# A change to a kernel

A Trainium2 kernel in raw Bass. Each change is traced through the code before it is run; then its result is given, and at the end why.

## The inputs

From the reference program:

~~~python
D_MODEL = 1024
BATCH = 1
SEQ = 2048
DEPTH = 1
DEC_BATCH = 8
DEC_SEQ = 8
PAST_LEN = 8192
PAGE_SIZE = 128
A_HEADS = 8
A_HEAD_DIM = 64
D_A = A_HEADS * A_HEAD_DIM
Q_BLOCK = 128
FORGET_BIAS = 3.0
B_HEADS = 4
B_KEY_DIM = 64
B_VAL_DIM = 128
D_BK = B_HEADS * B_KEY_DIM
D_B = B_HEADS * B_VAL_DIM
GLA_LOW_RANK = 16
GLA_TAU = 16.0
GLA_CHUNK = 64
D_C = D_MODEL // 2
CONV_W = 3
N_BRANCH = 3
EPS = 1e-6
SPLIT_SIZES = (D_A, D_A, D_A, A_HEADS, D_A,
               D_BK, D_BK, D_B, GLA_LOW_RANK, D_B,
               D_C, D_C, D_C, D_C,
               N_BRANCH * D_MODEL)
N_IN = sum(SPLIT_SIZES)
kernel_name = 'hybrid_fox_gla_shortconv_decode_step'
_drawn_inputs = setup_inputs
def setup_inputs(seed: int = 0) -> dict:
    key = jax.random.key(seed)
    ks = jax.random.split(key, 24)
    f32 = jnp.float32
    n_pages = PAST_LEN // PAGE_SIZE
    n_used = DEC_BATCH * n_pages
    n_pool = (n_used * 5) // 4
    def nrm(k, shape, s):
        return jax.random.normal(k, shape, f32) * s
    x_prompt = nrm(ks[0], (BATCH, SEQ, D_MODEL), 1.0)
    x_sample = nrm(ks[1], (DEC_BATCH, DEC_SEQ, D_MODEL), 1.0)
    cache_k = nrm(ks[2], (DEPTH, n_pool, PAGE_SIZE, A_HEADS, A_HEAD_DIM), 1.0)
    cache_v = nrm(ks[3], (DEPTH, n_pool, PAGE_SIZE, A_HEADS, A_HEAD_DIM), 1.0)
    cache_logf = jax.nn.log_sigmoid(FORGET_BIAS + nrm(ks[4], (DEPTH, n_pool, PAGE_SIZE, A_HEADS), 1.0))
    state_gla = nrm(ks[5], (DEPTH, DEC_BATCH, B_HEADS, B_KEY_DIM, B_VAL_DIM), 0.5)
    state_conv = nrm(ks[6], (DEPTH, DEC_BATCH, CONV_W - 1, D_C), 1.0)
    page_table = jax.random.permutation(ks[7], n_pool)[:n_used].reshape(DEC_BATCH, n_pages).astype(jnp.int32)
    g_norm = 1.0 + nrm(ks[8], (DEPTH, D_MODEL), 0.05)
    w_in = nrm(ks[9], (DEPTH, D_MODEL, N_IN), D_MODEL ** -0.5)
    b_forget = FORGET_BIAS + nrm(ks[10], (DEPTH, A_HEADS), 0.1)
    w_gla_up = nrm(ks[11], (DEPTH, GLA_LOW_RANK, D_BK), GLA_LOW_RANK ** -0.5)
    b_gla = nrm(ks[12], (DEPTH, D_BK), 0.01)
    g_gla = 1.0 + nrm(ks[13], (DEPTH, D_B), 0.05)
    conv_w = nrm(ks[14], (DEPTH, CONV_W, D_C), CONV_W ** -0.5)
    w_branch_a = nrm(ks[15], (DEPTH, D_A, D_MODEL), D_A ** -0.5)
    w_branch_b = nrm(ks[16], (DEPTH, D_B, D_MODEL), D_B ** -0.5)
    w_branch_c = nrm(ks[17], (DEPTH, D_C, D_MODEL), D_C ** -0.5)
    w_out = nrm(ks[18], (DEPTH, D_MODEL, D_MODEL), D_MODEL ** -0.5)
    g_final = 1.0 + nrm(ks[19], (D_MODEL,), 0.05)
    return {'x_prompt': x_prompt, 'x_sample': x_sample,
            'cache_k': cache_k, 'cache_v': cache_v, 'cache_logf': cache_logf,
            'state_gla': state_gla, 'state_conv': state_conv, 'page_table': page_table,
            'g_norm': g_norm, 'w_in': w_in, 'b_forget': b_forget, 'w_gla_up': w_gla_up,
            'b_gla': b_gla, 'g_gla': g_gla, 'conv_w': conv_w, 'w_branch_a': w_branch_a,
            'w_branch_b': w_branch_b, 'w_branch_c': w_branch_c, 'w_out': w_out, 'g_final': g_final}
def setup_inputs(seed=0):
    import zlib
    import numpy as np
    out = dict(_drawn_inputs(seed))
    spreads = {}
    factors = {'cache_logf': 5.088, 'b_gla': 8.0, 'g_gla': 3.897}
    for name, (base, spread) in spreads.items():
        noise = np.random.default_rng([zlib.crc32(name.encode()), seed]).standard_normal(out[name].shape)
        drawn = base * np.exp(spread * noise) if base else spread * noise
        out[name] = __import__('jax').numpy.asarray(drawn.astype(out[name].dtype))
    for name, factor in factors.items():
        out[name] = (out[name] * factor).astype(out[name].dtype)
    return out
~~~

## The kernel

This version passes the check below. Parts that the changes do not touch are left out, as marked.

~~~python
from contextlib import ExitStack
import concourse.bass as bass
from concourse import mybir
from concourse.alu_op_type import AluOpType as ALU
ACT = mybir.ActivationFunctionType
AX = mybir.AxisListType
F32 = mybir.dt.float32
F32R = mybir.dt.float32r
BF16 = mybir.dt.bfloat16
I32 = mybir.dt.int32
P = 128
D_MODEL = 1024
KC = D_MODEL // P
SEQ, DEC_BATCH, DEC_SEQ = 2048, 8, 8
PAST_LEN, PAGE = 8192, 128
# ... lines 16 to 19 left out
D_A = HEADS * HEAD_DIM
B_HEADS, B_KEY, B_VAL = 4, 64, 128
D_BK, D_B = B_HEADS * B_KEY, B_HEADS * B_VAL
LOW_RANK, GLA_TAU = 16, 16.0
D_C = D_MODEL // 2
CONV_W = 3
EPS = 1e-6
SAMPLE = DEC_BATCH * DEC_SEQ
PROMPT_TILES = SEQ // P
TILES = PROMPT_TILES + 1
ROWS = TILES * P
BLK = 512
Z_QA, Z_KA, Z_VA, Z_GA, Z_QKB, Z_VB, Z_GB, Z_XC, Z_BC, Z_CC, Z_GC, Z_MG = range(12)
# ... lines 33 to 35 left out
class Pool:
# ... lines 37 to 43 left out
    def sb(self, name, shape, dt=F32):
        return self.stack.enter_context(self.nc.sbuf_tensor(f"{self.phase}_{name}", shape, dt))
    def ps(self, name, shape, dt=F32):
        return self.stack.enter_context(self.nc.psum_tensor(f"{self.phase}_{name}", shape, dt))
    def sem(self, name):
        self.used.append(self.nc.alloc_semaphore(f"{self.phase}_{name}"))
        return self.used[-1]
    def sems(self, name, n):
        return [self.sem(f"{name}{i}") for i in range(n)]
class Arena:
    RING, W_RAW = 3, 6
    WORDS = 9 * D_MODEL
    def __init__(self, nc, stack):
        m = Pool(nc, stack, "arena")
        self.ident = m.sb("ident", [P, P])
        G = DEC_BATCH * CHUNKS
        def overlay(*tiles):
            with ExitStack() as own:
                return [own.enter_context(nc.sbuf_tensor(f"arena_{name}", shape, dt)) for name, shape, dt in tiles]
# ... lines 63 to 81 left out
        operands, mg2, mg1, mg0, self.h_hi, self.h_lo = overlay(
            ("operands", [P, 2, 2, 2, BLK], F32), *((f"mg{i}", [P, D_MODEL], F32) for i in (2, 1, 0)),
            *((name, [P, 2, D_A // P, P], F32R) for name in ("h_hi", "h_lo")))
        self.in_a, self.in_b = operands[:, :, 0], operands[:, :, 1]
        self.mg = [mg0[:], mg1[:], mg2[:]]
# ... lines 87 to 92 left out
        self.a_loaded, self.b_loaded, self.w_loaded = m.sem("a_loaded"), m.sem("b_loaded"), m.sems("w_loaded", D_A // P)
class Shared:
    def __init__(self, nc, stack, ring):
        m = Pool(nc, stack, "shared")
        aug = HEAD_DIM + 3
        def overlay(*tiles):
            with ExitStack() as own:
                return [own.enter_context(nc.sbuf_tensor(f"shared_{name}", shape, F32)) for name, shape in tiles]
# ... lines 101 to 119 left out
def project(nc, arena, x_all, g_norm, w_main, w_tail, h_ops, z, tail_t, kv_out, g_gla, conv_w, state_conv, ext_prompt, ext_sample,
            conv_prompt, conv_sample, y_c, w_up, b_gla, state_gla, o_gla, gla_prompt, gla_sample, b_forget, logf, logf_prompt,
            logf_sample):
    HT = PROMPT_TILES // 2
# ... lines 124 to 127 left out
    W_RING, Z_RING, PS_RING, H_RING, STAGES, AUX_RING = 7, 6, 3, 4, 3, 4
    HALO = CONV_W - 1
    LAST = TILES - 1
    ORDER = list(range(HT)) + [LAST] + list(range(HT, PROMPT_TILES))
    w_view = w_main.rearrange("(k p) (b n) -> b k p n", p=P, n=BLK)
    UNITS = [("va", i) for i in range(TILES)]
# ... lines 134 to 138 left out
    UNIT_OF = {x: u for u, x in enumerate(UNITS)}
# ... lines 140 to 188 left out
    for j in range(len(PAIRED)):
        for f in range(PHASES):
            if (j, f) != (len(PAIRED) - 1, PHASES - 1):
                for k, tp in enumerate((2, 4, 6, 7)):
                    at = UNIT_OF["sa", j, f] if k == HK - 1 and f in (0, 4) else UNIT_OF["mm", j, f, tp]
# ... lines 194 to 201 left out
    PART = {"r11": (0, 0), "r12": (1, 0), "r21": (0, 1), "r22": (1, 1)}
# ... lines 203 to 232 left out
    CONV_STEPS = 2 * CONV_W - 1
# ... lines 234 to 243 left out
    with ExitStack() as stack:
        m = Pool(nc, stack, "prj")
        ident, gain, taps, cu, x_in, w_raw = arena.ident, arena.gain, arena.taps, arena.cu, arena.x_in, arena.w_raw
# ... lines 247 to 269 left out
        with ExitStack() as first:
# ... lines 271 to 276 left out
            junk = early.sb("junk", [P, D_MODEL], BF16)
# ... lines 278 to 306 left out
        t_ps = m.ps("t_ps", [P, 2, BLK])
# ... lines 308 to 315 left out
        x_loaded = m.sems("x_loaded", 2)
        squared, logged, rstd_ready = m.sem("squared"), m.sem("logged"), m.sem("rstd_ready")
        x_ready, summed, turned = m.sem("x_ready"), m.sem("summed"), m.sem("turned")
        hi_ready, lo_ready = m.sem("hi_ready"), m.sem("lo_ready")
# ... lines 320 to 400 left out
        def rows_of(t):
            return SAMPLE if t == LAST else P
# ... lines 403 to 414 left out
        def operand_parts(i, n):
            kind = OPS[i][n][0]
            if kind == "ring":
                at = h_ring[:, ring_at(i, n) % H_RING]
# ... lines 419 to 421 left out
            at = stage[stage_at(i, n) % STAGES].bitcast(F32R)
# ... lines 423 to 429 left out
        def _(pool):
# ... lines 431 to 477 left out
            def convolve(t, step):
                r = slice(0, rows_of(t))
                at = t * CONV_STEPS
# ... lines 481 to 492 left out
            def distance(c, i):
# ... lines 494 to 498 left out
                size, at = (2 * halves[i], halves[i] - 1) if i < len(halves) else \
# ... lines 500 to 556 left out
        def _(sp):
# ... lines 558 to 566 left out
            def load_part(part, j, k):
# ... lines 568 to 583 left out
                side, rows = PART[part]
# ... lines 585 to 631 left out
            def store(u):
# ... lines 633 to 636 left out
                rows = slice(t * P, t * P + r)
# ... lines 638 to 657 left out
            def store_pads():
                sp.wait_ge(gla_filled, GLA_FILLED)
                rows = att[0:P - SAMPLE].rearrange("p h t -> p (h t)")
# ... lines 661 to 684 left out
            def gla(c, step):
                if step == -3:
                    rows = slice(c * P, (c + 1) * P)
# ... lines 688 to 995 left out
        def _(dve):
# ... lines 997 to 1082 left out
            def update(st, scale):
                for pair in range(PAIRS):
                    for hh in range(2):
                        at = (pair * 2 + hh) * B_VAL
# ... lines 1087 to 1239 left out
        def _(pe):
            pe.wait_ge(ident_ready, 1)
            def turn(i, n):
# ... lines 1243 to 1260 left out
                rows = SAMPLE if i == HT else P
# ... lines 1262 to 1264 left out
            def first_unit(i):
# ... lines 1266 to 1268 left out
                for part in range(2):
# ... lines 1270 to 1272 left out
                    for k in range(HK):
# ... lines 1274 to 1277 left out
                        if i == HT:
                            both = hs[:, part, k].rearrange("p a t -> p (a t)")
# ... lines 1280 to 1324 left out
            def sample_unit(u):
                _, j, f = UNITS[u]
                out = z_ps[:, u % PS_RING]
                for part in range(2):
                    op = (2, 0)[part] if f == 4 else part
                    for k in range(HK):
# ... lines 1331 to 1333 left out
                        both = hs[:, op, k].rearrange("p a t -> p (a t)")
                        pe.matmul(out, both, hi, start=(part == 0 and k == 0), stop=False, skip_group_check=True)
                        mm = pe.matmul(out[0:SAMPLE], hs[:, op, k, 0], lo, start=False, stop=(part == 1 and k == HK - 1),
                                       skip_group_check=True)
# ... lines 1338 to 1340 left out
            def gla(c, step):
# ... lines 1342 to 1369 left out
                elif step == 11:
# ... lines 1371 to 1373 left out
                    for h in range(B_HEADS):
                        out = o_ps[:, h * B_VAL:(h + 1) * B_VAL]
                        mm = pe.matmul(out, att[:, h], v_in[:, c % 2, h * B_VAL:(h + 1) * B_VAL], start=(h == 0), stop=False,
                                       skip_group_check=True)
                        if c < LAST:
                            mm = pe.matmul(out, q_in[:, h // 2, h % 2], state[:, h // 2], start=False, stop=True,
                                           skip_group_check=True)
# ... lines 1381 to 1441 left out
def attend_prompt(nc, arena, shared, z, kv_out, y_a, cache_logf, cache_k, cache_v, page_table, decay_past):
# ... lines 1443 to 1454 left out
    TURN_ORDER = [x for c in range(GROUPS) for x in ((0, c), (1, c))]
# ... lines 1456 to 1460 left out
    with ExitStack() as stack:
# ... lines 1462 to 1477 left out
        ident = arena.ident
# ... lines 1479 to 1492 left out
        t_ps = m.ps("t_ps", [P, 2, BLK])
# ... lines 1494 to 1706 left out
        def _(act):
# ... lines 1708 to 1713 left out
            class ScalarPart(Part):
                def turn(self, h, n):
                    is_q, c = TURN_ORDER[n]
                    hh, at = h % 2, slice(c * BLK, (c + 1) * BLK)
# ... lines 1718 to 1730 left out
                def turn_max(self, h, g):
                    at = slice(g * BLK, (g + 1) * BLK)
# ... lines 1733 to 1751 left out
        def _(dve):
            def pad(x, hh, done):
                dve.memset(x[HEAD_DIM:P, hh].bitcast(F32), 0.0).then_inc(done, 1)
            class VectorPart(Part):
# ... lines 1756 to 1767 left out
                def turn(self, h, n):
                    is_q, c = TURN_ORDER[n]
                    hh, at = h % 2, slice(c * BLK, (c + 1) * BLK)
# ... lines 1771 to 1846 left out
        def _(pe):
            class TensorPart(Part):
# ... lines 1849 to 1854 left out
                def turn(self, h, n):
# ... lines 1856 to 1868 left out
                    if before >= 0:
                        was_q, at = TURN_ORDER[before]
# ... lines 1871 to 1892 left out
                def maximum(self, h, u):
# ... lines 1894 to 1900 left out
                    end = (i + 1) * P
# ... lines 1902 to 1930 left out
                def weigh(self, s):
# ... lines 1932 to 1944 left out
                    pe.matmul(o[0:HEAD_DIM + 1], v_hi[:, hh, j], lo, start=False, stop=(n + 1 in FIN_END),
                              skip_group_check=True).then_inc(pv_done, 1)
# ... lines 1947 to 1953 left out
def attend_sample(nc, arena, shared, z, cache_k, cache_v, logf, decay_past, y_a, o_gla, branch_a):
    CP = CHUNK_PAGES
# ... lines 1956 to 1965 left out
    with ExitStack() as stack:
        m = Pool(nc, stack, "sa")
        table, k_raw, tok, ident = arena.table, arena.k_raw, arena.tok, arena.ident
# ... lines 1969 to 2012 left out
        t_ps = m.ps("t_ps", [P, 2, BLK])
# ... lines 2014 to 2039 left out
        def rows(slot):
# ... lines 2041 to 2055 left out
        def _(sp):
# ... lines 2057 to 2087 left out
            sp.dma_start(arena.in_a[:, 0, 1], z[Z_GA, 0:P, :]).then_inc(arena.a_loaded, 16)
# ... lines 2089 to 2093 left out
        def _(pool):
# ... lines 2095 to 2119 left out
            def place(n):
# ... lines 2121 to 2128 left out
                for hh in range(2):
                    part = slice(hh * HEAD_DIM, (hh + 1) * HEAD_DIM)
                    for c0, src in ((0, qT_hi), (R, qT_lo)):
                        at = c0 + hh * DEC_SEQ
# ... lines 2133 to 2135 left out
            def low_values(w):
                pool.wait_ge(vhi_ready, w + 1)
                for half in range(2):
                    at = slice(half * (CP // 2), (half + 1) * (CP // 2))
                    pool.tensor_tensor(v_lo[:, w % 2, at], v_of(w)[:, at], v_hi[:, w % 2, at].bitcast(F32),
                                       ALU.subtract).then_inc(vlo_ready, 1)
# ... lines 2142 to 2149 left out
        def _(act):
# ... lines 2151 to 2155 left out
            def high(g, j):
                act.wait_ge(turned, g * CP + (j + 1))
                act.copy(kT_hi[:, g % 2, :, j * PAGE:(j + 1) * PAGE], heads_of(t_ps[:, j % 2])).then_inc(khi_ready, 1)
            def move(g):
                act.wait_ge(scored, g + 1)
                act.copy(addend[R:P, g % 2], s_ps[R:P, g % 2]).then_inc(moved, 1)
            def place(g):
                act.wait_ge(d_loaded[g % 2], 16 * (g // 2 + 1))
                wait_from(act, added, g - 1)
                act.copy(addend[0:2 * HEADS, g % 2], d_raw[:, g % 2]).then_inc(d_placed, 1)
# ... lines 2166 to 2168 left out
            def take(g):
                act.wait_ge(added, g + 1)
                wait_from(act, exp_done, g // 2 - 1)
                act.copy(scores[rows(g % 2), g // 2 % 2, 0:CK], s_ps[0:R, g % 2]).then_inc(taken, 1)
# ... lines 2173 to 2187 left out
            def halves(s, slot):
                act.wait_ge(p_turned, s + 1)
                wait_from(act, weighed, 2 * (s - 1) + slot + 1)
                act.copy(p_both[:, slot, :, 0:R], p_ps[:].rearrange("p (j r) -> p j r", j=CP)[:, :, rows(slot)]).then_inc(phi_ready, 1)
            def halves_new(n):
                wait_from(act, weighed, (n - 1) * CHUNKS + 1)
                act.copy(pn_both[0:SAMPLE, 0:R], x_ps[0:SAMPLE, R:P]).then_inc(pnhi_ready, 1)
# ... lines 2195 to 2209 left out
            act.copy(kn_hi[:], heads_of(o_ps[:, 1])[:, :, 0:SAMPLE]).then_inc(pre_scalar, 1)
            for g in range(G + 7):
# ... lines 2212 to 2222 left out
                if g == 1:
                    act.wait_ge(mask_done, 1)
                    act.copy(mask[:].rearrange("p n t -> p (n t)"), x_ps[0:R]).then_inc(mask_ready, 1)
# ... lines 2226 to 2231 left out
                if c == 1 and n < DEC_BATCH:
                    if n == 0:
                        act.wait_ge(cleared, CLEARED)
                        act.wait_ge(dn_loaded, 32)
                        act.copy(addend_n[0:2 * HEADS], dn_raw[:]).then_inc(dn_placed, 1)
                    act.wait_ge(new_scored, n + 1)
                    act.copy(addend_n[R:P], x_ps[R:P, 0:SAMPLE]).then_inc(new_moved, 1)
# ... lines 2239 to 2252 left out
        def _(dve):
            def low_keys(g, j):
                dve.wait_ge(khi_ready, g * CP + (j + 1))
                at = slice(j * PAGE, (j + 1) * PAGE)
                dve.tensor_tensor(kT_lo[:, g % 2, :, at], heads_of(t_ps[:, j % 2]), kT_hi[:, g % 2, :, at].bitcast(F32),
                                  ALU.subtract).then_inc(klo_ready, 1)
# ... lines 2259 to 2262 left out
            def take_new(n):
                dve.wait_ge(new_added, n + 1)
                wait_from(dve, exp_done, n * PER - 1)
                dve.tensor_tensor(scores[0:R, 0, CK:WIDE], x_ps[0:R, 0:SAMPLE], mask[:, n], ALU.add).then_inc(new_taken, 1)
# ... lines 2267 to 2273 left out
            def swap(s):
                dve.wait_ge(reduced, s + 1)
                for to in range(2):
                    dve.tensor_copy(low_swap[rows(to), s % 2:s % 2 + 1], low_max[rows(1 - to), s % 2:s % 2 + 1]).then_inc(swapped, 1)
# ... lines 2278 to 2287 left out
            def low(s, slot):
                dve.wait_ge(phi_ready, 2 * s + 2)
                dve.tensor_tensor(p_both[:, slot, :, R:P], p_ps[:].rearrange("p (j r) -> p j r", j=CP)[:, :, rows(slot)],
                                  p_both[:, slot, :, 0:R].bitcast(F32), ALU.subtract).then_inc(plo_ready, 1)
            def low_new(n):
                dve.wait_ge(pnhi_ready, n + 1)
                dve.tensor_tensor(pn_both[0:SAMPLE, R:P], x_ps[0:SAMPLE, R:P], pn_both[0:SAMPLE, 0:R].bitcast(F32),
                                  ALU.subtract).then_inc(pnlo_ready, 1)
            def keep(s):
# ... lines 2297 to 2301 left out
                else:
                    dve.wait_ge(alpha_done, s - s // PER)
                    dve.scalar_tensor_tensor(out=o_acc[:], in0=o_acc[:], scalar=alpha[:, s % 2:s % 2 + 1], in1=o_ps[:, s % 2],
                                             op0=ALU.mult, op1=ALU.add).then_inc(kept, 1)
            def sums(n, i):
# ... lines 2307 to 2313 left out
                elif i == 1:
                    dve.tensor_reduce(half_sum[:], weighted[:], AX.X, ALU.add).then_inc(sum_step, 1)
                elif i == 2:
                    for to in range(2):
                        dve.tensor_copy(other_sum[rows(to)], half_sum[rows(1 - to)]).then_inc(sum_step, 1)
                elif i == 3:
                    dve.tensor_tensor(total[:], half_sum[:], other_sum[:], ALU.add).then_inc(sum_step, 1)
                else:
                    dve.reciprocal(recip[:], total[:]).then_inc(sum_step, 1)
            def divide(n):
# ... lines 2324 to 2327 left out
                dve.scalar_tensor_tensor(out=o_sb[:], in0=o_acc[0:R], scalar=recip[0:R, 0:1], in1=o_low[:],
                                         op0=ALU.mult, op1=ALU.add).then_inc(o_ready, 1)
# ... lines 2330 to 2335 left out
            dve.tensor_tensor(qT_lo[:], qT[:], qT_hi[:].bitcast(F32), ALU.subtract).then_inc(pre_vector, 1)
            dve.wait_ge(pre_scalar, 2)
            dve.tensor_tensor(kn_lo[:], heads_of(o_ps[:, 1])[:, :, 0:SAMPLE], kn_hi[:].bitcast(F32), ALU.subtract).then_inc(pre_vector, 1)
            for g in range(G + 7):
# ... lines 2340 to 2352 left out
                if g == 1:
# ... lines 2354 to 2358 left out
                    dve.tensor_tensor(new_neg[:], new_neg[:], new_hi[:].bitcast(F32), ALU.subtract).then_inc(new_step, 1)
# ... lines 2360 to 2370 left out
                if g == 1:
# ... lines 2372 to 2374 left out
                    dve.tensor_tensor(vn_lo[:], tok[:, 2], vn_hi[:].bitcast(F32), ALU.subtract).then_inc(pre_vector, 1)
# ... lines 2376 to 2390 left out
        def _(pe):
# ... lines 2392 to 2398 left out
            def score(n, out, hi, lo):
                for pair in range(PAIRS):
                    q = q_of(n)[:, pair * P:(pair + 1) * P]
                    pe.matmul(out, q, hi(pair), start=(pair == 0), stop=False, skip_group_check=True)
                    mm = pe.matmul(out[0:R], q[:, 0:R], lo(pair), start=False, stop=(pair == PAIRS - 1), skip_group_check=True)
# ... lines 2404 to 2414 left out
            def third_pass(g):
# ... lines 2416 to 2418 left out
                pe.matmul(s_ps[:, g % 2], lift_r[:], addend[:, g % 2], start=False, stop=True, skip_group_check=True).then_inc(added, 1)
            def lift_new(n):
                pe.wait_ge(new_moved, n + 1)
                pe.wait_ge(dn_placed, 1)
                pe.matmul(x_ps[:, 0:SAMPLE], lift_r[:], addend_n[:], start=False, stop=True, skip_group_check=True).then_inc(new_added, 1)
            def turn_weights(s):
# ... lines 2425 to 2428 left out
                if first_seg(s):
                    n = s // PER
                    pe.wait_ge(new_taken, n + 1)
                    pe.transpose(x_ps[0:SAMPLE, R:P], probs[0:R, s % 2, CK:WIDE], ident[0:R, 0:R])
                for j in range(CP):
                    mm = pe.transpose(p_ps[:, j * P:(j + 1) * P], probs[:, s % 2, j * PAGE:(j + 1) * PAGE], ident[:])
                mm.then_inc(p_turned, 1)
            def weigh(w, half):
# ... lines 2437 to 2443 left out
                if half == 0 and slot == 0 and first_seg(s):
                    pe.wait_ge(pnlo_ready, s // PER + 1)
                    pe.wait_ge(pre_vector, 5)
                    k = slice(0, SAMPLE)
                    pe.matmul(out, pn_both[k], vn_hi[k], start=True, stop=False, skip_group_check=True)
                    pe.matmul(out[0:R], pn_both[k, 0:R], vn_lo[k], start=False, stop=False, skip_group_check=True)
                for j in range(half * (CP // 2), (half + 1) * (CP // 2)):
                    begin = slot == 0 and j == 0 and not first_seg(s)
                    end = slot == 1 and j == CP - 1
                    pe.matmul(out, p_both[:, slot, j], v_hi[:, slot, j], start=begin, stop=False, skip_group_check=True)
                    mm = pe.matmul(out[0:R], p_both[:, slot, j, 0:R], v_lo[:, slot, j], start=False, stop=end, skip_group_check=True)
# ... lines 2455 to 2457 left out
            for i in range(2):
                for pair in range(PAIRS):
                    mm = pe.transpose(o_ps[:, i, pair * P:(pair + 1) * P], tok[:, i, pair * P:(pair + 1) * P], ident[:])
# ... lines 2461 to 2489 left out
                    turn_weights(s)
                if c == 1 and n < DEC_BATCH:
                    lift_new(n)
def merge_and_project(nc, arena, z, y_a, o_gla, y_c, x_all, branches, w_out, g_final, y_prompt, y_sample):
    CH = D_A // P
    NB = 3
# ... lines 2496 to 2501 stand in the diff
    RAW, RAW_SLOT = 4, (2, 3, 0, 1)
    with ExitStack() as stack:
        m = Pool(nc, stack, "mo")
        ident, in_a, in_b, mg, raw, mt0 = arena.ident, arena.in_a, arena.in_b, arena.mg, arena.raw, arena.mt0
        h_hi, h_lo = arena.h_hi, arena.h_lo
        eps = m.sb("eps", [P, 1])
        square = m.sb("square", [P, B_HEADS, B_VAL])
        sumsq, log_ms, rstd = (m.sb(x, [P, 2, B_HEADS]) for x in ("sumsq", "log_ms", "rstd"))
        sumsq2, log_ms2, rstd2 = (m.sb(x, [P, 2]) for x in ("sumsq2", "log_ms2", "rstd2"))
        merged = m.sb("merged", [P, TILES, D_MODEL])
        with ExitStack() as first:
            w = first.enter_context(nc.sbuf_tensor("mo_w", [P, NB, CH, 2, D_MODEL], F32R))
            in_c = first.enter_context(nc.sbuf_tensor("mo_in_c", [P, BLK], F32))
        wo = m.sb("wo", [P, KC, 2, D_MODEL], F32R)
# ... lines 2516 to 2521 stand in the diff
        t_ps = m.ps("t_ps", [P, 2, CH, P])
        def turned_tile(t):
            return t_ps[:].rearrange("p a k c -> p (a k) c") if t % 2 == 0 else \
                acc[:, 2].rearrange("p h (k c) -> p (h k) c", c=P)
        def stage_of(s):
            return arena.branch_a[:, s] if s < CH else merged[:, STAGE + s]
        eps_ready = m.sem("eps_ready")
        a_loaded, b_loaded = (arena.a_loaded, m.sem("a_loaded1")), (arena.b_loaded, m.sem("b_loaded1"))
        c_loaded = m.sem("c_loaded")
        mg_loaded = m.sems("mg_loaded", NB)
        w_loaded = arena.w_loaded + m.sems("w_loaded", W_SLICES - CH)
        whi_ready, wlo_ready = m.sem("whi_ready"), m.sem("wlo_ready")
        squared, logged, rstd_ready = m.sem("squared"), m.sem("logged"), m.sem("rstd_ready")
        y_ready, turned = m.sem("y_ready"), m.sem("turned")
        hi_ready, lo_ready, acc_done = m.sem("hi_ready"), m.sem("lo_ready"), m.sem("acc_done")
        gated, added = m.sem("gated"), m.sem("added")
        raw_loaded = m.sems("raw_loaded", RAW)
        wohi_ready, wolo_ready = m.sem("wohi_ready"), m.sem("wolo_ready")
        gain_loaded, x_loaded = m.sem("gain_loaded"), m.sems("x_loaded", 2)
# ... lines 2541 to 2553 stand in the diff
                pool.wait_ge(gated, NB * t + i + 1)
                wait_from(pool, added, 2 * t + i - 1)
                pool.tensor_tensor(merged[:, t], merged[:, t], mg[i], ALU.add).then_inc(added, 1)
# ... lines 2557 to 2570 stand in the diff
                sp.dma_start(in_b[:, t % 2, 0], o_gla[rows, :]).then_inc(b_loaded[t % 2], 16)
# ... lines 2572 to 2587 stand in the diff
            def load_raw(k):
                if k < RAW:
                    sp.wait_ge(turned, NB * (LAST - 1 + k // 2) + k % 2 + 1)
                else:
                    sp.wait_ge(wolo_ready, k - RAW + 1)
                sp.dma_start(raw[:, RAW_SLOT[k % RAW]], w_out[0, k * P:(k + 1) * P, :]).then_inc(raw_loaded[k % RAW], 16)
            def load_x(t):
                if t < 2:
# ... lines 2596 to 2608 stand in the diff
            load_c(0)
            load_mg(0, 0)
            for s in range(2 * CH, 3 * CH):
                load_w(s)
            load_mg(0, 1)
            load_a(1)
            load_mg(0, 2)
# ... lines 2616 to 2628 left out
            for k in range(RAW, KC):
# ... lines 2630 to 2637 left out
            for par in range(2):
                sp.wait_ge(stored[par], 16 * len(range(par, TILES, 2)))
        @block.scalar
        def _(act):
            act.preload_act_table_set(TABLES)
            act.wait_ge(eps_ready, 1)
            def split(s):
                act.wait_ge(w_loaded[s], 16)
                act.copy(w[:, s // CH, s % CH, 0], stage_of(s)).then_inc(whi_ready, 1)
            def stats(t):
                par = t % 2
                act.wait_ge(b_loaded[par], 32 * (t // 2 + 1))
                wait_from(act, y_ready, 2 * (t - 1))
                for h in range(B_HEADS):
                    act.activation(square[:, h], in_b[:, par, 0, h * B_VAL:(h + 1) * B_VAL], ACT.Square,
                                   accum_out=sumsq[:, par, h:h + 1]).then_inc(squared, 1)
                act.wait_ge(squared, B_HEADS * (t + 1))
                act.activation(log_ms[:, par], sumsq[:, par], ACT.Ln, bias=eps[:, 0:1], scale=1.0 / B_VAL).then_inc(logged, 1)
                act.wait_ge(logged, t + 1)
                act.activation(rstd[:, par], log_ms[:, par], ACT.Exp, scale=-0.5).then_inc(rstd_ready, 1)
# ... lines 2658 to 2664 stand in the diff
                act.copy(wo[:, k, 0], raw[:, RAW_SLOT[k % RAW]]).then_inc(wohi_ready, 1)
            def high_merged(t):
                act.wait_ge(m_turned, t + 1)
                if t == 0:
                    act.wait_ge(added, 2 * LAST + 1)
                elif t == 1:
# ... lines 2671 to 2679 stand in the diff
                act.activation(log_ms2[:, par:par + 1], sumsq2[:, par:par + 1], ACT.Ln, bias=eps[:, 0:1],
                               scale=1.0 / D_MODEL).then_inc(logged2, 1)
                act.wait_ge(logged2, t + 1)
                wait_from(act, y_done, t - 1)
                act.activation(rstd2[:, par:par + 1], log_ms2[:, par:par + 1], ACT.Exp, scale=-0.5).then_inc(rstd2_ready, 1)
            split(0)
# ... lines 2686 to 2690 left out
            split(CH)
            split(CH + 1)
            high(1)
            for s in range(CH + 2, 3 * CH):
                split(s)
            for u, (t, i) in enumerate(UNITS):
# ... lines 2697 to 2700 left out
            for k in range(CH):
                split_out(k)
            high_merged(0)
            for k in range(CH, KC):
# ... lines 2705 to 2710 left out
        def _(dve):
            def split(s):
                dve.wait_ge(whi_ready, s + 1)
                dve.tensor_tensor(w[:, s // CH, s % CH, 1], stage_of(s), w[:, s // CH, s % CH, 0].bitcast(F32),
                                  ALU.subtract).then_inc(wlo_ready, 1)
            def make_y(t, i):
                par = t % 2
                if i == 0:
                    dve.wait_ge(a_loaded[par], 32 * (t // 2 + 1))
                    dve.tensor_tensor(in_a[:, par, 0], in_a[:, par, 0], in_a[:, par, 1], ALU.mult).then_inc(y_ready, 1)
                elif i == 1:
                    dve.wait_ge(rstd_ready, t + 1)
                    for h in range(B_HEADS):
                        c = slice(h * B_VAL, (h + 1) * B_VAL)
                        last = dve.scalar_tensor_tensor(out=in_b[:, par, 0, c], in0=in_b[:, par, 0, c],
                                                        scalar=rstd[:, par, h:h + 1], in1=in_b[:, par, 1, c],
                                                        op0=ALU.mult, op1=ALU.mult)
# ... lines 2728 to 2738 stand in the diff
                dve.wait_ge(wohi_ready, k + 1)
                dve.tensor_tensor(wo[:, k, 1], raw[:, RAW_SLOT[k % RAW]], wo[:, k, 0].bitcast(F32),
# ... lines 2741 to 2751 stand in the diff
                                         op0=ALU.mult, op1=ALU.mult).then_inc(y_done, 1)
            make_y(0, 0)
            split(0)
            split(1)
            low(0)
            split(2)
            split(3)
            make_y(0, 1)
            split(CH)
            split(CH + 1)
            low(1)
            for s in range(CH + 2, 3 * CH):
                split(s)
            for u, (t, i) in enumerate(UNITS):
                if u >= 1 and u < LAST_U:
                    low(u + 1)
                if u + 2 <= LAST_U and u >= 0:
                    make_y(*UNITS[u + 2])
                if u == LAST_U:
                    for k in range(CH):
                        split_out(k)
                    low_merged(0)
                    split_out(CH)
                    split_out(CH + 1)
                gate(u)
            for k in range(CH + 2, KC):
# ... lines 2778 to 2784 left out
        def _(pe):
            def turn(u):
                t, i = UNITS[u]
                if i < 2:
                    pe.wait_ge(y_ready, 2 * t + i + 1)
                else:
# ... lines 2791 to 2798 stand in the diff
                pe.wait_ge(lo_ready, u + 1)
                wait_from(pe, gated, u - 2)
                for h in range(NH):
                    if h == 1 and u < LAST_U:
                        turn(u + 1)
                    elif h == 1:
                        turn_merged(0)
                    c = slice(h * BLK, (h + 1) * BLK)
# ... lines 2807 to 2815 stand in the diff
                if t == 0:
                    pe.wait_ge(lo_ready, LAST_U + 1)
                elif t == 1:
# ... lines 2819 to 2826 stand in the diff
                if t >= 2:
                    pe.wait_ge(out_ready, t - 1)
                else:
                    pe.wait_ge(gated, NB * LAST + t + 1)
                x = mt[t % 2]
                for k in range(KC):
                    if k == KC // 2 and t < LAST:
# ... lines 2834 to 2839 stand in the diff
                                           start=(k == 0 and a == 0 and b == 0), stop=(k == KC - 1 and a == 1))
                mm.then_inc(out_done, 1)
            turn(0)
            for u in range(len(UNITS)):
                unit(u)
            for t in range(TILES):
                project(t)
def build(nc, a, o):
# ... lines 2848 to 2858 left out
    y_c = scratch("yc_scratch", [ROWS, D_C])
    with ExitStack() as stack:
        arena = Arena(nc, stack)
        kv_out = {Z_KA: (o["k_prompt"], o["k_sample"]), Z_VA: (o["v_prompt"], o["v_sample"])}
        project(nc, arena, a["x_all"], a["g_norm"], a["w_main"], a["w_tail"], h_ops, z, tail_t,
                kv_out, a["g_gla"], a["conv_w"],
                a["state_conv"], ext_prompt, ext_sample, o["conv_prompt"], o["conv_sample"], y_c,
# ... lines 2866 to 2871 left out
        merge_and_project(nc, arena, z, y_a, o_gla, y_c, a["x_all"], [a["w_branch_a"], a["w_branch_b"], a["w_branch_c"]],
                          a["w_out"], a["g_final"], o["y_prompt"], o["y_sample"])
def layout(inputs):
    import numpy as np
    a = {k: np.ascontiguousarray(v) for k, v in inputs.items()}
    x_all = np.zeros((ROWS, D_MODEL), a["x_prompt"].dtype)
    x_all[:SEQ] = a["x_prompt"][0]
    x_all[SEQ:SEQ + SAMPLE] = a["x_sample"].reshape(SAMPLE, D_MODEL)
# ... lines 2880 to 2885 left out
    out.update(x_all=x_all, w_main=main, w_tail=w_tail)
    return out
INPUTS = ("x_all", "w_main", "w_tail", "cache_k", "cache_v", "cache_logf", "state_gla", "state_conv", "page_table",
          "g_norm", "b_forget", "w_gla_up", "b_gla", "g_gla", "conv_w", "w_branch_a", "w_branch_b", "w_branch_c",
          "w_out", "g_final")
OUTPUTS = {
    "y_prompt": (1, SEQ, D_MODEL), "y_sample": (DEC_BATCH, DEC_SEQ, D_MODEL),
# ... lines 2893 to 2911 left out
~~~

## The check

Each version is built for the chip and then run in the instruction-level simulator with its race detector on. The run must end, and the outputs must be finite and agree with the reference within bounds. A version can fail by a data race, a semaphore race, a deadlock, NaN or inf, wrong values, a read of memory that it has not written, or a refusal by the build. The simulator fills memory that was never written with NaN and refuses most reads of bytes that still belong to an earlier tile.

## Change 1, to the kernel above

~~~diff
--- before.py
+++ after.py
@@ -2496,6 +2496,7 @@
     NH = D_MODEL // BLK
     UNITS = [(t, i) for t in range(TILES) for i in range(NB)]
     LAST = TILES - 1
+    MID = TILES // 2
     LAST_U = len(UNITS) - 1
     W_SLICES = NB * CH
     STAGE = TILES - W_SLICES
@@ -2516,6 +2517,7 @@
         mt1 = m.sb("mt1", [P, 2, KC, P], F32R)
         out = m.sb("out", [P, 2, D_MODEL])
         junk = m.sb("junk", [P, D_MODEL])
+        both = m.sb("both", [P, SAMPLE])
         gain = m.sb("gain", [P, D_MODEL])
         mt = [mt0, mt1]
         acc = m.ps("acc", [P, NB, NH, BLK])
@@ -2541,13 +2543,19 @@
         m_turned, mhi_ready, mlo_ready = m.sem("m_turned"), m.sem("mhi_ready"), m.sem("mlo_ready")
         out_done, out_ready = m.sem("out_done"), m.sem("out_ready")
         squared2, logged2, rstd2_ready = m.sem("squared2"), m.sem("logged2"), m.sem("rstd2_ready")
+        both_set, low_copied, joined = m.sem("both_set"), m.sem("low_copied"), m.sem("joined")
         y_done, stored = m.sem("y_done"), m.sems("stored", 2)
         block = stack.enter_context(nc.Block())
+        def tile_of(t):
+            return t if t < MID else LAST if t == MID else t - 1
+        def first_of(t):
+            return tile_of(t) * P
         def rows_of(t):
-            return SAMPLE if t == LAST else P
+            return SAMPLE if t == MID else P
         @block.gpsimd
         def _(pool):
             pool.memset(eps[:], EPS).then_inc(eps_ready, 1)
+            pool.tensor_tensor(both[:], ident[:, 0:SAMPLE], ident[:, SAMPLE:P], ALU.add).then_inc(both_set, 1)
             for t, i in UNITS:
                 if i == 0:
                     continue
@@ -2557,14 +2565,14 @@
         @block.sync
         def _(sp):
             def load_a(t):
-                n, rows = rows_of(t), slice(t * P, t * P + rows_of(t))
+                n, rows = rows_of(t), slice(first_of(t), first_of(t) + rows_of(t))
                 if t == 1:
                     sp.wait_ge(wlo_ready, 1)
                 wait_from(sp, turned, NB * (t - 2) + 1)
                 sp.dma_start(in_a[0:n, t % 2, 0], y_a[rows, :]).then_inc(a_loaded[t % 2], 16)
-                sp.dma_start(in_a[:, t % 2, 1], z[Z_GA, t * P:(t + 1) * P, :]).then_inc(a_loaded[t % 2], 16)
+                sp.dma_start(in_a[:, t % 2, 1], z[Z_GA, first_of(t):first_of(t) + P, :]).then_inc(a_loaded[t % 2], 16)
             def load_b(t):
-                rows = slice(t * P, (t + 1) * P)
+                rows = slice(first_of(t), first_of(t) + P)
                 if t == 1:
                     sp.wait_ge(wlo_ready, 2)
                 wait_from(sp, turned, NB * (t - 2) + 2)
@@ -2572,16 +2580,18 @@
                 sp.dma_start(in_b[:, t % 2, 1], z[Z_GB, rows, :]).then_inc(b_loaded[t % 2], 16)
             def load_c(t):
                 wait_from(sp, turned, NB * (t - 1) + 3)
-                sp.dma_start(in_c[0:rows_of(t)], y_c[t * P:t * P + rows_of(t), :]).then_inc(c_loaded, 16)
+                sp.dma_start(in_c[0:rows_of(t)], y_c[first_of(t):first_of(t) + rows_of(t), :]).then_inc(c_loaded, 16)
             def load_mg(t, i):
                 if i == 0:
                     wait_from(sp, gated, NB * (t - 1) + 1)
                 else:
                     wait_from(sp, added, 2 * (t - 1) + i)
-                src = z[Z_MG + NH * i:Z_MG + NH * (i + 1), t * P:(t + 1) * P, :].rearrange("b p n -> p b n")
+                n = rows_of(t)
+                src = z[Z_MG + NH * i:Z_MG + NH * (i + 1), first_of(t):first_of(t) + n, :].rearrange("b p n -> p b n")
                 if t == 0 and i > 0:
                     sp.wait_ge(wlo_ready, CH + 1 - i)
-                sp.dma_start(mg[i].rearrange("p (h n) -> p h n", n=BLK), src).then_inc(mg_loaded[i], 16)
+                for at in range(0, P, n):
+                    sp.dma_start(mg[i][at:at + n].rearrange("p (h n) -> p h n", n=BLK), src).then_inc(mg_loaded[i], 16)
             def load_w(s):
                 i, k = s // CH, s % CH
                 sp.dma_start(stage_of(s), branches[i][0, k * P:(k + 1) * P, :]).then_inc(w_loaded[s], 16)
@@ -2596,13 +2606,13 @@
                     sp.wait_ge(acc_done, LAST_U + 1)
                 else:
                     sp.wait_ge(stored[t % 2], 16 * (t // 2))
-                sp.dma_start(out[:, t % 2], x_all[t * P:(t + 1) * P, :]).then_inc(x_loaded[t % 2], 16)
+                sp.dma_start(out[:, t % 2], x_all[first_of(t):first_of(t) + P, :]).then_inc(x_loaded[t % 2], 16)
             def store(t):
                 sp.wait_ge(y_done, t + 1)
-                if t == LAST:
+                if t == MID:
                     sp.dma_start(y_sample.rearrange("n t d -> (n t) d"), out[0:SAMPLE, t % 2]).then_inc(stored[t % 2], 16)
                 else:
-                    dst = y_prompt.rearrange("n t d -> (n t) d")[t * P:(t + 1) * P, :]
+                    dst = y_prompt.rearrange("n t d -> (n t) d")[first_of(t):first_of(t) + P, :]
                     sp.dma_start(dst, out[:, t % 2]).then_inc(stored[t % 2], 16)
             for s in range(CH, 2 * CH):
                 load_w(s)
@@ -2658,7 +2668,8 @@
             def high(u):
                 act.wait_ge(turned, u + 1)
                 wait_from(act, acc_done, u - 1)
-                act.copy(h_hi[:, u % 2], t_ps[:, u % 2]).then_inc(hi_ready, 1)
+                n = rows_of(UNITS[u][0])
+                act.copy(h_hi[:, u % 2, :, 0:n], t_ps[:, u % 2, :, 0:n]).then_inc(hi_ready, 1)
             def split_out(k):
                 act.wait_ge(raw_loaded[k % RAW], 16 * (k // RAW + 1))
                 act.wait_ge(acc_done, NB * LAST + (1 if k < CH else 2))
@@ -2671,9 +2682,14 @@
                     act.wait_ge(acc_done, LAST_U + 1)
                 else:
                     act.wait_ge(out_done, t - 1)
-                act.copy(mt[t % 2][:, 0], turned_tile(t)).then_inc(mhi_ready, 1)
+                n = rows_of(t)
+                act.copy(mt[t % 2][:, 0, :, 0:n], turned_tile(t)[:, :, 0:n]).then_inc(mhi_ready, 1)
             def stats_out(t):
                 par = t % 2
+                if t == MID:
+                    act.wait_ge(out_done, t + 1)
+                    act.wait_ge(squared2, t)
+                    act.copy(junk[0:SAMPLE].rearrange("p (h n) -> p h n", n=BLK), acc[SAMPLE:P, par]).then_inc(low_copied, 1)
                 act.wait_ge(out_ready, t + 1)
                 act.activation(junk[:], out[:, par], ACT.Square, accum_out=sumsq2[:, par:par + 1]).then_inc(squared2, 1)
                 act.wait_ge(squared2, t + 1)
@@ -2728,11 +2744,13 @@
                     last.then_inc(y_ready, 1)
             def low(u):
                 dve.wait_ge(hi_ready, u + 1)
-                dve.tensor_tensor(h_lo[:, u % 2], t_ps[:, u % 2], h_hi[:, u % 2].bitcast(F32), ALU.subtract).then_inc(lo_ready, 1)
+                n = rows_of(UNITS[u][0])
+                dst = h_hi[:, u % 2, :, n:P] if n < P else h_lo[:, u % 2]
+                dve.tensor_tensor(dst, t_ps[:, u % 2, :, 0:n], h_hi[:, u % 2, :, 0:n].bitcast(F32), ALU.subtract).then_inc(lo_ready, 1)
             def gate(u):
                 t, i = UNITS[u]
                 dve.wait_ge(acc_done, u + 1)
-                dve.wait_ge(mg_loaded[i], 16 * (t + 1))
+                dve.wait_ge(mg_loaded[i], 16 * (t + (1 if t < MID else 2)))
                 dst = merged[:, t] if i == 0 else mg[i]
                 dve.tensor_tensor(dst, acc[:, i].rearrange("p h n -> p (h n)"), mg[i], ALU.mult).then_inc(gated, 1)
             def split_out(k):
@@ -2741,11 +2759,17 @@
                                   ALU.subtract).then_inc(wolo_ready, 1)
             def low_merged(t):
                 dve.wait_ge(mhi_ready, t + 1)
-                dve.tensor_tensor(mt[t % 2][:, 1], turned_tile(t), mt[t % 2][:, 0].bitcast(F32), ALU.subtract).then_inc(mlo_ready, 1)
+                n = rows_of(t)
+                dst = mt[t % 2][:, 0, :, n:P] if n < P else mt[t % 2][:, 1]
+                dve.tensor_tensor(dst, turned_tile(t)[:, :, 0:n], mt[t % 2][:, 0, :, 0:n].bitcast(F32), ALU.subtract).then_inc(mlo_ready, 1)
             def finish(t):
                 par = t % 2
                 dve.wait_ge(out_done, t + 1)
                 dve.wait_ge(x_loaded[par], 16 * (t // 2 + 1))
+                if t == MID:
+                    dve.wait_ge(low_copied, 1)
+                    dve.tensor_tensor(out[0:SAMPLE, par], out[0:SAMPLE, par], junk[0:SAMPLE], ALU.add).then_inc(joined, 1)
+                    dve.wait_ge(joined, 1)
                 dve.tensor_tensor(out[:, par], acc[:, par].rearrange("p h n -> p (h n)"), out[:, par], ALU.add).then_inc(out_ready, 1)
                 dve.wait_ge(rstd2_ready, t + 1)
                 dve.scalar_tensor_tensor(out=out[:, par], in0=out[:, par], scalar=rstd2[:, par:par + 1], in1=gain[:],
@@ -2791,8 +2815,9 @@
                     pe.wait_ge(c_loaded, 16 * (t + 1))
                 wait_from(pe, lo_ready, u - 1)
                 src = in_a[:, t % 2, 0] if i == 0 else in_b[:, t % 2, 0] if i == 1 else in_c[:]
+                n = rows_of(t)
                 for k in range(CH):
-                    mm = pe.transpose(t_ps[:, u % 2, k], src[:, k * P:(k + 1) * P], ident[:])
+                    mm = pe.transpose(t_ps[:, u % 2, k, 0:n], src[0:n, k * P:(k + 1) * P], ident[0:n, 0:n])
                 mm.then_inc(turned, 1)
             def unit(u):
                 t, i = UNITS[u]
@@ -2807,9 +2832,15 @@
                     for k in range(CH):
                         if t == 0 and h == 0:
                             pe.wait_ge(wlo_ready, i * CH + k + 1)
-                        pe.matmul(acc[:, i, h], h_hi[:, u % 2, k], w[:, i, k, 0, c], start=(k == 0), stop=False)
+                        begin, end = k == 0, k == CH - 1
+                        if t == MID:
+                            pe.matmul(acc[:, i, h], h_hi[:, u % 2, k], w[:, i, k, 0, c], start=begin, stop=False, skip_group_check=True)
+                            mm = pe.matmul(acc[0:SAMPLE, i, h], h_hi[:, u % 2, k, 0:SAMPLE], w[:, i, k, 1, c],
+                                           start=False, stop=end, skip_group_check=True)
+                            continue
+                        pe.matmul(acc[:, i, h], h_hi[:, u % 2, k], w[:, i, k, 0, c], start=begin, stop=False)
                         pe.matmul(acc[:, i, h], h_hi[:, u % 2, k], w[:, i, k, 1, c], start=False, stop=False)
-                        mm = pe.matmul(acc[:, i, h], h_lo[:, u % 2, k], w[:, i, k, 0, c], start=False, stop=(k == CH - 1))
+                        mm = pe.matmul(acc[:, i, h], h_lo[:, u % 2, k], w[:, i, k, 0, c], start=False, stop=end)
                 mm.then_inc(acc_done, 1)
             def turn_merged(t):
                 pe.wait_ge(added, 2 * (t + 1))
@@ -2819,8 +2850,14 @@
                     pe.wait_ge(gated, LAST_U + 1)
                 else:
                     pe.wait_ge(mlo_ready, t - 1)
+                if t == MID:
+                    pe.wait_ge(both_set, 1)
                 for k in range(KC):
-                    mm = pe.transpose(turned_tile(t)[:, k], merged[:, t, k * P:(k + 1) * P], ident[:])
+                    part = merged[:, t, k * P:(k + 1) * P]
+                    if t == MID:
+                        mm = pe.matmul(turned_tile(t)[:, k, 0:SAMPLE], part, both[:], start=True, stop=True)
+                    else:
+                        mm = pe.transpose(turned_tile(t)[:, k], part, ident[:])
                 mm.then_inc(m_turned, 1)
             def project(t):
                 pe.wait_ge(mlo_ready, t + 1)
@@ -2834,6 +2871,15 @@
                         turn_merged(t + 1)
                     if t == 0:
                         pe.wait_ge(wolo_ready, k + 1)
+                    if t == MID:
+                        for h in range(NH):
+                            c = slice(h * BLK, (h + 1) * BLK)
+                            pe.matmul(acc[:, t % 2, h], x[:, 0, k], wo[:, k, 0, c], start=(k == 0), stop=False, skip_group_check=True)
+                        for h in range(NH):
+                            c = slice(h * BLK, (h + 1) * BLK)
+                            mm = pe.matmul(acc[0:SAMPLE, t % 2, h], x[:, 0, k, 0:SAMPLE], wo[:, k, 1, c],
+                                           start=False, stop=(k == KC - 1), skip_group_check=True)
+                        continue
                     for a, b in ((0, 0), (0, 1), (1, 0)):
                         for h in range(NH):
                             mm = pe.matmul(acc[:, t % 2, h], x[:, a, k], wo[:, k, b, h * BLK:(h + 1) * BLK],
~~~

### Trace

1. The diff, in order.
 - Constants: `MID = TILES // 2` = 8 (TILES 17, LAST 16).
 - `both`, [P, 64] F32, is placed between `junk` and `gain`. New semaphores are `both_set`, `low_copied`, `joined`.
 - `tile_of`, `first_of` and `rows_of` put the sample tile at position 8.
 - Pool writes `both` from `ident`.
 - The SP loads and stores use `first_of`. `load_mg` issues two DMAs at t = 8.
 - `high` and `low` put hi in columns 0:64 and lo in 64:128 of `h_hi`. `gate` changes its `mg_loaded` count.
 - `high_merged` and `low_merged` do the same in `mt0`. `stats_out` and `finish` fold acc rows 64:128 through `junk`.
 - PE: narrow transposes, packed matmuls, a matmul with `both`, and a packed final projection.

2. Row mapping. `tile_of`: 0..7 map to 0..7, 8 to 16, 9..16 to 8..15. `first_of(8)` = 2048, `first_of(9)` = 1024, `first_of(16)` = 1920. Every row block is visited once, and `store(8)` goes to `y_sample`. The ranges stay inside ROWS = 2176.

3. `mg_loaded` counts. At t = 7, 8 × 16 = 128 and the wait is 16 × 8. At t = 8 two DMAs add 32, giving 160, and the wait is 16 × 10 = 160. At t = 16 the total is 288 and the wait is 16 × 18. Can another DMA stand in for one of the pair? The next load waits on `gated` or `added` of position 8, which needs 160 first, so both have landed.

4. Packed units at t = 8, u = 24..26. `high` writes h_hi columns 0:64 after `turned`; `low` waits `hi_ready` and writes columns 64:128; PE waits `lo_ready`. The full matmul gives rows 0:64 = hi·w_hi and rows 64:128 = lo·w_hi. The second matmul adds hi·w_lo to rows 0:64 without clearing bits. Both halves are gated by the same 64 mg rows. The arithmetic is that of the three-pass form.

5. Merged turn. `both[r, c]` is meant to be 1 where r mod 64 = c, so `part`.T @ `both` sums the halves into [128, 64]. For t = 8 the destination is `t_ps`; each k is a complete start/stop group, so the clearing of bits over a bank harms nothing. The operands are F32 in SBUF and the output is F32 PSUM: legal. The value of `both` at that time still needs checking.

6. Final fold. ACT waits `out_done` 9 and `squared2` 8, so the Square of tile 7 has finished with `junk`; it copies acc[64:128, 0] into junk[0:64]. DVE waits `low_copied` 1, adds into `out`, waits `joined`, then adds acc. ACT's next write of `junk` waits `out_ready` 9, which follows the reading add. PE's project(9) uses acc[:, 1], another pair of banks. Nothing collides here.

7. Where does `both` live? `w` and `in_c` are entered on the inner stack `first`, whose `with` closes before `wo`, `mt1`, `out`, `junk`, `both`, `gain` are entered. Thus the later tensors take the bytes that `w` gave up. The waits agree with that: `split_out` for k < CH waits `acc_done` NB * LAST + 1, the last unit of branch 0, and wo[:, 0:4] is 4 × 8192 = 32768 bytes, just the size of w[:, 0]. Likewise `load_x` for t < 2 and `high_merged(1)` wait `acc_done` LAST_U + 1 before using new tensors.

8. Offsets per partition from the start of `w`: `wo` 0..65536, `mt1` to 73728, `out` to 81920, `junk` to 86016, `both` 86016..86272, `gain` to 90368. `w` is 3 × 4 × 2 × 4096 = 98304 bytes, `in_c` another 2048, so the total space does not grow. Offset 86016 is slice 21 of 4096 bytes: i = 2, k = 2, part 1. So `both` is the first 64 words of w[:, 2, 2, 1].

9. Who else writes those bytes? DVE `split(10)` writes `w[:, s // CH, s % CH, 1]` with s // CH = 2 and s % CH = 2: the same slice. It runs in `for s in range(CH + 2, 3 * CH)`, before the first `gate`. Pool writes `both` right after the `eps` memset, with no wait.

10. Is anything ordering these two writes? DVE's split waits `whi_ready` 11; ACT's split(10) waits `w_loaded[10]` and earlier `eps_ready` 1. `eps_ready` is posted by the memset in front of the `both` write, not by the write itself. `both_set` is waited on only by PE in `turn_merged(8)`. Pool's next posts are on `added`, after `gated`, which DVE raises only after all splits. The left-out lines cannot supply a `both_set` ordering for an early Pool write unless an unseen wait stands between; all the printed split waits are present, and none covers it. The two writes are unordered.

11. Does the usual timing help? Pool's write will normally land early, then split(10) puts low weights over it. Units of branch 2 read w[:, 2, 2, 1] through position 16. Then `turn_merged(8)` multiplies by whatever is there: low halves of weights, not a folded identity. So even with an order, the sample rows would come out wrong, or the read would be refused as bytes of another tile. Moreover, if Pool's write came late, it would spoil w for every tile. The first PE reads of w are not ordered after `both_set` either.

12. Neighbours. `gain` moves 256 bytes up, now reaching slice 22, still inside `w`; its load's wait stands in left-out lines, so nothing is concluded. `merged` staging uses slots 9..16 (STAGE 5 + s, s = 4..11), and gate(24) at t = 8 writes slot 8, so that is untouched by the reorder.

13. Weighing. The packed arithmetic and counts hold. The fault is `both` in memory that `w` still uses: an unordered Pool/DVE write pair met at split(10), before the corrupted value is read by PE at `turn_merged(8)`. The unordered pair exists on every schedule and comes first; wrong sample values or a refused stale read would follow. The forecast is a data race.

Verdict before the run: it fails with a data race (chance of passing: 4 in 100).

### Result

The version failed with a data race.

~~~text
RaceCondition: Single-core race (core 0)
WRITE(mo_w) without proper synchronization with prior op WRITE(mo_both) which is Pool instruction #1206, but this WRITE is only synchronized with Pool instructions through #1205.
Prior Instruction I-44141 :  PL TensorTensor out=[dt.float32@mo_both_set:[[64, 128], [1, 64]]] in=[dt.float32@arena_ident_set:[[128, 128], [1, 64]], dt.float32@arena_ident_set+64:[[128, 128], [1, 64]]] op=AluOpType.add  update:S[mo_both_set]++1
Current Instruction I-45149 : DVE TensorTensor wait:S[mo_whi_ready]>=11 out=[dt.float32r@mo_w_set+21504:[[24576, 128], [1, 1024]]] in=[dt.float32@mo_merged_set+15360:[[17408, 128], [1, 1024]], dt.float32@mo_w_set+20480:[[24576, 128], [1, 1024]]] op=AluOpType.subtract  update:S[mo_wlo_ready]++1
~~~

## Trying a fix

Steps 8 to 10 found it: Pool #1206 is the unwaited `both` write, while I-45149 is `split(10)` writing `w` from word 21504, byte 86016. The write must follow every use of `w`; after Pool's loop, the last `gated` wait supplies that without extra space.

~~~diff
--- before.py
+++ after.py
@@ -2556,5 +2556,4 @@
         def _(pool):
             pool.memset(eps[:], EPS).then_inc(eps_ready, 1)
-            pool.tensor_tensor(both[:], ident[:, 0:SAMPLE], ident[:, SAMPLE:P], ALU.add).then_inc(both_set, 1)
             for t, i in UNITS:
                 if i == 0:
@@ -2563,4 +2562,5 @@
                 wait_from(pool, added, 2 * t + i - 1)
                 pool.tensor_tensor(merged[:, t], merged[:, t], mg[i], ALU.add).then_inc(added, 1)
+            pool.tensor_tensor(both[:], ident[:, 0:SAMPLE], ident[:, SAMPLE:P], ALU.add).then_inc(both_set, 1)
         @block.sync
         def _(sp):
~~~

Pool's last loop wait is `gated` 51, raised after `acc_done` 51, so all splits and all PE reads of `w` precede the write. `turn_merged(8)` still waits `both_set`, and no part of Pool's loop depends on it, so no deadlock arises. Space is unchanged. The remaining risks are the shifted `gain`, whose load is left out, and a fault in the packed projection that the race hid. Chance of passing: 88 in 100.

The patched version passed the check.

The pass confirms the moved write and its order. The patched version was not run on a chip. The patch cures the fault, giving up the early fill of `both`. The forecast's "last loop wait is `gated` 51" is inexact: `wait_from(pool, added, 2 * t + i - 1)` follows; `gated` 51 is the last wait on `gated`. Its "must follow every use of `w`" is stricter than the rule: the uses of the bytes that `both` takes are enough. Another place is an allocation before `first` opens, at 256 bytes per partition.

## Why change 1 failed

The rule that decides comes from the code's reuse of bytes: a tile in reused bytes may be written only after the old tile's last use of those bytes. In the printed lines `wo`, `mt1` and `out` obey it through `acc_done` waits; `both` did not exist before the change.

A chip would be harmed too (not run): the Trainium skill, in its big-picture architecture page, says that unsynchronised access to the same memory is a real hazard.

The trace in hindsight. The forecast was right, and by the true cause. Steps 7 to 10 decided it and hold.

Step 11 is too wide: "even with an order, the sample rows would come out wrong" does not hold for every order. The patched version writes `both` after the last read of `w`, and the sample rows pass. For the same reason a late write need not "spoil w for every tile". Its alternative of a refused read did not show in any run.

The second fault of step 11, weight values read as the fold matrix, is absent from the patched version. That pass also bears out the counts and the arithmetic of steps 3 to 6 and the shifted `gain` of step 12, in the simulator only. Step 10 leaned partly on left-out lines; the message confirms it.

To carry over. When a change adds a tile after a scope that hands its bytes on, compute the tile's offset and check that its first write waits for the old tile's last use of those bytes. A constant filled at the start of a phase belongs outside such a range; inside it, the fill has to move behind that last use.
